# A change to a kernel

A Trainium2 kernel in raw Bass. Each change is traced through the code before it is run; then its result is given, and at the end why.

## The inputs

From the reference program:

~~~python
D_MODEL = 1024
BATCH = 1
SEQ = 256
DEPTH = 2
N_HEADS = 16
HEAD_DIM = D_MODEL // N_HEADS
D_FF = 4 * D_MODEL
N_A_LAYERS = DEPTH // 2
N_B_LAYERS = DEPTH - N_A_LAYERS
MOBA_BLOCK = 256
MOBA_TOPK = 3
MOBA_Q_CHUNK = 16
FOX_Q_BLOCK = 128
RMS_EPS = 1e-6
NEG_INF = -1e30
DEPTH_2 = 1
EXPAND = 2
D_MIX = EXPAND * D_MODEL
D_SSD = D_MIX // 2
D_MLA = D_MIX - D_SSD
SSD_HEAD_DIM = 64
SSD_HEADS = D_SSD // SSD_HEAD_DIM
SSD_GROUPS = 2
SSD_HPG = SSD_HEADS // SSD_GROUPS
SSD_STATE = 128
CONV_WIDTH = 4
CHUNK = 128
MLA_HEADS = 8
QK_NOPE = 64
QK_ROPE = 32
QK_DIM = QK_NOPE + QK_ROPE
V_HEAD = D_MLA // MLA_HEADS
Q_LORA = 384
KV_LORA = 256
ROPE_THETA = 10000.0
Q_BLOCK = 128
D_FF_2 = 2816
N_MOD = 9
EPS = 1e-6
D_CONV = D_SSD + 2 * SSD_GROUPS * SSD_STATE
IN_WIDTHS = (D_SSD, D_SSD, SSD_GROUPS * SSD_STATE, SSD_GROUPS * SSD_STATE,
             SSD_HEADS, Q_LORA, KV_LORA, QK_ROPE)
D_IN_PROJ = sum(IN_WIDTHS)
IN_SPLITS = tuple(int(v) for v in np.cumsum(IN_WIDTHS)[:-1])
def setup_inputs(seed=0):
    out = dict(first_inputs(seed))
    for name, value in second_inputs(seed + 1).items():
        if name != "x":
            out[name + "_2"] = value
    return out
def setup_inputs(seed=0):
    import zlib
    import numpy as np
    out = dict(_drawn_inputs(seed))
    spreads = {}
    factors = {'attn_norm': 8.0,
     'kv_norm': 8.0,
     'mlp_norm': 3.275,
     'final_norm': 2.708,
     'conv_b_2': 7.442,
     'd_skip_2': 7.442,
     'ssd_norm_w_2': 3.302,
     'q_norm_w_2': 8.0,
     'kv_norm_w_2': 3.142,
     'mla_norm_w_2': 3.257,
     'norm_ffn2_2': 3.438}
    for name, (base, spread) in spreads.items():
        noise = np.random.default_rng([zlib.crc32(name.encode()), seed]).standard_normal(out[name].shape)
        drawn = base * np.exp(spread * noise) if base else spread * noise
        out[name] = __import__('jax').numpy.asarray(drawn.astype(out[name].dtype))
    for name, factor in factors.items():
        out[name] = (out[name] * factor).astype(out[name].dtype)
    return out
~~~

## The kernel

This version passes the check below. Parts that the changes do not touch are left out, as marked.

~~~python
from contextlib import ExitStack
import numpy as np
import concourse.bass as bass
from concourse import mybir
ALU = mybir.AluOpType
ACT = mybir.ActivationFunctionType
AX_X = mybir.AxisListType.X
F32 = mybir.dt.float32
F32R = mybir.dt.float32r
I32 = mybir.dt.int32
U32 = mybir.dt.uint32
P = 128
S = 256
TT = S // P
D = 1024
CT = D // P
H = 16
DH = D // H
F1 = 4096
F2 = 2816
HM = 8
# ... lines 22 to 24 left out
VH = 128
# ... lines 26 to 29 left out
SEG = S + P
# ... lines 31 to 37 left out
U_V = 3
# ... lines 39 to 42 left out
WOVEN = 10
# ... lines 44 to 53 left out
U_Z = U_TAIL + 14
U_OUT = U_Z + 4
U_FFN2 = U_OUT + 8
# ... lines 57 to 63 left out
STAGES = ["attn0", "o0", "mlp0", "kv", "q", "o1", "mlp1", "ffn1", "mix", "lat", "mla", "ssd", "ffn2"]
PAIRS = {s: 3 if s == "lat" else 4 for s in STAGES}
PAIR0 = {s: sum(PAIRS[r] for r in STAGES[:i]) for i, s in enumerate(STAGES)}
TR_STAGES = [s for s in STAGES if s not in ("q", "o0", "o1")]
TR0 = {s: sum(PAIRS[r] for r in TR_STAGES[:i]) for i, s in enumerate(TR_STAGES)}
# ... lines 69 to 75 stand in the diff
          ("c_2", 8), ("conv_b_2", 12)]
ROWS_B = [("b_ada_2", 72), ("conv_w_2", 48)]
COL_A = {n: sum(k for _, k in ROWS_A[:i]) for i, (n, _) in enumerate(ROWS_A)}
COL_B = {n: sum(k for _, k in ROWS_B[:i]) for i, (n, _) in enumerate(ROWS_B)}
NA = sum(k for _, k in ROWS_A)
# ... lines 81 to 85 left out
def build(nc, t_in, out):
    g = t_in
    with ExitStack() as ctx:
# ... lines 89 to 96 left out
        xn = sb("xn", [P, TT, D])
# ... lines 98 to 103 left out
        work = sb("work", [P, 6 * SEG])
        stage = sb("stage", [P, 11264])
        gB = sb("gB", [P, D])
# ... lines 107 to 121 left out
        sums = sb("sums", [P, 8])
# ... lines 123 to 126 left out
        rs = sb("rs", [P, TT, H])
        rinv = sb("rinv", [P, TT, H])
# ... lines 129 to 135 left out
        ps = ctx.enter_context(nc.psum_tensor("ps", [P, 8, 512], F32))
# ... lines 137 to 153 left out
        xs = st[:, 4096:6144].rearrange("p (t n) -> p t n", t=TT)
# ... lines 155 to 161 left out
        mix_diag = st[:, 10240:11264].rearrange("p (c n) -> p c n", c=CT)
        sq_scratch = st[:, 9216:10240].rearrange("p (t n) -> p t n", t=TT)
# ... lines 164 to 219 left out
        exped = sem("exped")
        p_tr = sem("p_tr")
        p_copied = sem("p_copied")
        pv_done = sem("pv_done")
        o_ready = sem("o_ready")
# ... lines 225 to 236 left out
        gate_done = sem("gate_done")
# ... lines 238 to 284 left out
        y_done = sem("y_done")
        y_ready = sem("y_ready")
        ssd_sq = sem("ssd_sq")
        mla_sq = sem("mla_sq")
# ... lines 289 to 308 left out
        def bank(b, n=512):
            return ps[:, b, 0:n]
        def banks(b, n):
            return ps[:].rearrange("p b n -> p (b n)")[:, 512 * b:512 * b + n]
# ... lines 313 to 336 left out
        def _(sp):
            for t in range(TT):
                sp.dma_start(x[:, t], g["x"][0, t * P:(t + 1) * P, :]).then_inc(x_landed, 16)
            def load(n, s, src, land=None):
# ... lines 341 to 343 left out
                sp.dma_start(w_view(raw, s, kn, w), src).then_inc(w_landed[s], 16)
# ... lines 345 to 415 left out
            for t in range(TT):
                for v in range(2):
                    cols = slice(512 * v, 512 * v + 512)
                    sp.wait_ge(out_ready, 2 * t + v + 1)
                    sp.dma_start(out[0, t * P:(t + 1) * P, cols], x[:, t, cols]).then_inc(stored, 16)
            sp.wait_ge(stored, 32 * TT)
        @block.gpsimd
        def _(pool):
            G = nc.gpsimd
            n = [0]
            def link(ins):
                n[0] += 1
                ins.then_inc(pstep, 1)
                pool.wait_ge(pstep, n[0])
# ... lines 430 to 463 left out
            pool.wait_ge(pv_done, H)
# ... lines 465 to 467 left out
            pool.wait_ge(pv_done, 2 * H)
            fetch_part(ADA0, ADA1)
        @block.scalar
        def _(act):
# ... lines 472 to 488 left out
            def splits(upto):
                while done[0] <= upto:
                    split(done[0], slot(done[0]), unit_size(done[0]))
                    done[0] += 1
            def square(j):
                for t in range(TT):
# ... lines 495 to 498 left out
                    A.activation(xn[:, t], x[:, t], ACT.Square, accum_out=sums[:, t:t + 1]).then_inc(sq_done, 1)
            def gained(stage_name, dst, gain, shift=None, npairs=4, bank_of=TBANK, ntiles=CT, first=0):
                for j in range(first, npairs):
# ... lines 502 to 505 left out
                    for q in range(n):
                        c = 2 * j + q
                        src = ps[:, bank_of[j], q * S:(q + 1) * S]
                        if shift is None:
                            ins = A.activation(dst[:, c], src, ACT.Copy, scale=gain(c))
                        else:
                            ins = A.activation(dst[:, c], src, ACT.Identity, scale=gain(c), bias=shift(c))
                    ins.then_inc(in_hi, 1)
            def scale_rows(idx):
                act.wait_ge(r_ready, idx + 1)
                A.activation(xn[:, 1], x[:, 1], ACT.Copy, scale=newt[:, 2, 1:2]).then_inc(xn1_done, 1)
            def gate_copy(k, factor):
                act.wait_ge(gate_ps, k + 1)
                A.activation(gB[:], banks(0, D), ACT.Copy, scale=factor).then_inc(gate_done, 1)
            def part_squares(b, t):
                for v in range(2):
                    cols = slice(512 * v, 512 * v + 512)
                    act.wait_ge(x_part, 4 * b + 2 * t + v + 1)
                    ins = A.activation(fscr[:, 2 * t + v] if b == 0 else xn[:, t, cols], x[:, t, cols], ACT.Square, scale=D ** -0.5,
                                       accum_out=sums[:, 2 * t + v:2 * t + v + 1])
                if b == 0:
                    for v in range(2):
                        act.wait_ge(xg_part, 2 * t + v + 1)
                        ins = A.activation(fscr[:, 4 + 2 * t + v], xn[:, t, 512 * v:512 * v + 512], ACT.Square, scale=D ** -0.5,
                                           accum_out=sums[:, 4 + 2 * t + v:5 + 2 * t + v])
                ins.then_inc(sq_part, 1)
            def part_norm(b, ahead):
                for t in range(TT):
# ... lines 534 to 537 left out
                    cols = slice(512 * t, D)
                    A.activation(xn[:, t, cols], (xn if b == 0 else x)[:, t, cols], ACT.Copy,
                                 scale=newt[:, 2, t:t + 1]).then_inc(xn_act, 1)
            def plain(h0, j, dst):
                act.wait_ge(pv_done, h0 + 4 * (j + 1))
                A.activation(dst.rearrange("p c n -> p (c n)"), bank(4 + j % 2), ACT.Copy).then_inc(in_hi, 1)
            def head_exp(hg, h, src, scale):
                act.wait_ge(maxed, hg + 1)
                if h >= 2:
                    act.wait_ge(p_tr, hg - 1)
                b = h % 2
                A.activation(pb[:, b, 0:P], src(b)[:, 0:P], ACT.Exp, bias=nmx[:, b, 0:1], scale=scale,
                             accum_out=rs[:, 0, h:h + 1])
                A.activation(pb[:, b, P:SEG], src(b)[:, P:SEG], ACT.Exp, bias=nmx[:, b, 1:2], scale=scale,
                             accum_out=rs[:, 1, h:h + 1]).then_inc(exped, 1)
            def p_copy(hg, h):
                act.wait_ge(p_tr, hg + 1)
                if h >= 2:
                    act.wait_ge(pv_done, hg - 1)
                A.activation(pt[:, h % 2], bank(2 + h % 2, SEG), ACT.Copy).then_inc(p_copied, 1)
            def mla_heads(h0, scale):
                for h in range(HM):
                    head_exp(h0 + h, h, lambda b: bank(b, SEG), scale)
                    if h == 1:
# ... lines 562 to 569 stand in the diff
                if u >= 2:
                    act.wait_ge(conv_out, u - 1)
                for q in range(2):
                    c = 2 * u + q
                    ins = A.activation(conv_buf(u)[:, q], ps[:, X_BANK[u], q * S:(q + 1) * S], ACT.Identity,
# ... lines 575 to 580 left out
            def kv_copy(half):
                act.wait_ge(w_used, U_KV[half] + 1)
                src = banks(0, 768).rearrange("p (h n) -> p h n", h=4)
                A.activation(ktok[:, 0].rearrange("p (h n) -> p h n", h=HM)[:, 4 * half:4 * half + 4, 0:NOPE],
                             src[:, :, 0:NOPE], ACT.Copy)
                A.activation(vm[:, 0].rearrange("p (h n) -> p h n", h=HM)[:, 4 * half:4 * half + 4],
                             src[:, :, NOPE:192], ACT.Copy).then_inc(mq_tok, 1)
            def block_heads(n0, h0, att):
                def p_exp(h):
                    head_exp(h0 + h, h, lambda b: bank(b, SEG), DH ** -0.5)
                splits(n0 + U_V + 5)
                p_exp(0)
                p_exp(1)
                tok_copy(att, 4, vt[:, 0])
                for h in range(H):
                    p_copy(h0 + h, h)
                    if h % 2 == 0 and h < WOVEN:
# ... lines 598 to 607 stand in the diff
                act.wait_ge(r_ready, idx + 1)
                A.activation(dst, banks(b0, dst.shape[1]), ACT.Copy, scale=newt[:, 2, 0:1]).then_inc(tok_copied, 1)
            def chunk(cs, used_units, b, silu, buf):
                cs1 = cs + 1
                act.wait_ge(w_used, used_units)
# ... lines 613 to 615 left out
                if silu:
                    A.activation(hr, bank(b), ACT.Silu).then_inc(gated, 1)
                    act.wait_ge(h_sq, cs1)
                    A.activation(hh[:, buf].rearrange("p c n -> p (c n)"), hs, ACT.Copy).then_inc(h_hi, 1)
                else:
                    A.activation(hr, bank(b), ACT.Relu).then_inc(gated, 1)
                    act.wait_ge(gated, cs1)
                    A.activation(hh[:, buf].rearrange("p c n -> p (c n)"), hr, ACT.Square).then_inc(h_hi, 1)
            def mlp(n0, c0):
                def body(i):
                    for j in range(MLP_BODY):
                        chunk(i * MLP_BODY + (c0 + j), up_end(n0, i, j, 2, MLP_BODY), 4 + j, False, j)
# ... lines 628 to 634 left out
                chunk(c0 + CH1 - 1, n0 + 2 * (CH1 - 1), 4, False, 0)
            def swiglu(n0, c0):
                def body(i):
                    for j in range(FFN_BODY):
# ... lines 639 to 642 left out
                        chunk(i * FFN_BODY + (c0 + j), used, 4 + 2 * j, True, j)
# ... lines 644 to 654 left out
                chunk(c0 + CH2 - 1, n0 + 3 * (CH2 - 1) + 1, 4, True, 0)
            col = lambda tab, cols, name, off=0: (lambda c: tab[:, cols[name] + off + c:cols[name] + off + c + 1])
            def load_rows(tbl, names, row0):
                for name, k in names:
                    v = g[name]
                    src = {1: lambda: v.rearrange("(r n) -> r n", n=P),
# ... lines 661 to 663 left out
                    act.dma_start(rows[row0[name]:row0[name] + k, tbl, :], src).then_inc(landed_, 16)
# ... lines 665 to 721 left out
            A.activation(tail[:, 0], banks(0, TAILW), ACT.Copy).then_inc(tail_act, 1)
            act.wait_ge(tail_act, 1)
            act.wait_ge(tail_dve, 1)
            for t in range(TT):
                A.activation(xn[:, t, 0:QL], tail[:, t, CQ0:CQ0 + QL], ACT.Square, accum_out=sums[:, t:t + 1])
                ins = A.activation(xn[:, t, QL:QL + KVL], tail[:, t, CKV0:CKV0 + KVL], ACT.Square,
                                   accum_out=sums[:, 2 + t:3 + t])
# ... lines 729 to 747 left out
            A.activation(qtok[:, 0], banks(0, 768), ACT.Copy).then_inc(mq_tok, 1)
# ... lines 749 to 764 left out
            A.activation(xs[:, 0], banks(0, D), ACT.Copy).then_inc(xs_tok, 1)
            conv_silu(5)
            splits(U_Z + 3)
            act.wait_ge(w_used, U_Z + 2)
            A.activation(z[:, :, 0:512], ps[:, 6:8], ACT.Silu).then_inc(z_done, 1)
            act.wait_ge(mqk_T, 2)
            for b in range(4):
                ins = A.activation(qTm[0:QK, 2 * b:2 * b + 2], ps[0:QK, b].rearrange("p (h n) -> p h n", h=2), ACT.Copy)
# ... lines 773 to 785 stand in the diff
            act.wait_ge(r_ready, 3)
            A.activation(xn[:, 1], xn[:, 1], ACT.Copy, scale=newt[:, 2, 1:2]).then_inc(mla_act, 1)
            act.wait_ge(ac_done, 1)
            for h in range(H):
                act.wait_ge(row_ps, h + 1)
                if h >= 2:
                    act.wait_ge(dec_m, h - 1)
                b = h % 2
                A.activation(tb[:, b, 0:S], bank(b, S), ACT.Exp, bias=nac[:, 0, h:h + 1])
# ... lines 795 to 800 stand in the diff
                act.wait_ge(y_ready, t + 1)
                for gr in range(2):
                    ins = A.activation(xn[:, t, 512 * gr:512 * gr + 512], xs[:, t, 512 * gr:512 * gr + 512],
                                       ACT.Square, accum_out=sums[:, 2 * t + gr:2 * t + gr + 1])
                ins.then_inc(ssd_sq, 1)
            splits(U_OUT + 4)
# ... lines 807 to 810 left out
            gate_copy(2, 0.5)
# ... lines 812 to 815 left out
        def _(dve):
# ... lines 817 to 819 left out
            def link(ins):
                n[0] += 1
                ins.then_inc(dstep, 1)
                dve.wait_ge(dstep, n[0])
# ... lines 824 to 830 left out
            def splits(upto):
                while done[0] <= upto:
                    split(done[0], slot(done[0]), unit_size(done[0]))
                    done[0] += 1
            norms = [0]
            def rstd(cols, width, ready=None):
                m, guess, y, p = (newt[:, k, 0:cols] for k in range(4))
                link(V.tensor_scalar(m, sums[:, 0:cols], 1.0 / width, EPS, ALU.mult, ALU.add))
                link(V.tensor_scalar(guess.bitcast(U32), m.bitcast(U32), 1, None, ALU.logical_shift_right))
                link(V.tensor_scalar(y.bitcast(I32), guess.bitcast(I32), -1.0, float(0x5F3759DF), ALU.mult, ALU.add))
                for step in range(3):
                    link(V.scalar_tensor_tensor(p, y, -0.5, m, ALU.mult, ALU.mult))
                    link(V.tensor_tensor(p, p, y, ALU.mult))
                    ins = V.scalar_tensor_tensor(y, p, 1.5, y, ALU.add, ALU.mult)
# ... lines 845 to 860 left out
            def norm(j):
                dve.wait_ge(sq_done, 2 * j + 2)
                r = rstd(2, D, r_ready)
                V.tensor_scalar(xn[:, 0], x[:, 0], r[:, 0:1], None, ALU.mult).then_inc(xn_done, 1)
            def flat(a):
                return a.rearrange("p c n -> p (c n)")
            def gained(stage_name, hi, lo, gain, shift=None, npairs=4, bank_of=TBANK, ntiles=CT, first=0):
                for j in range(first, npairs):
                    dve.wait_ge(in_hi, PAIR0[stage_name] + j + 1)
                    for q in range(min(2, ntiles - 2 * j)):
                        c = 2 * j + q
                        src = ps[:, bank_of[j], q * S:(q + 1) * S]
                        if shift is None:
                            ins = V.scalar_tensor_tensor(lo[:, c], src, gain(c), hi[:, c].bitcast(F32),
                                                         ALU.mult, ALU.subtract)
                        else:
                            if j >= 2 and q == 0:
                                dve.wait_ge(in_ready, PAIR0[stage_name] + j - 1)
                            ins = V.tensor_scalar(tmp2[:, j % 2, q * S:(q + 1) * S], src, gain(c), shift(c),
                                                  ALU.mult, ALU.add)
                    if shift is not None:
                        link(ins)
                        ins = V.tensor_tensor(flat(lo[:, 2 * j:2 * j + 2]), tmp2[:, j % 2],
                                              flat(hi[:, 2 * j:2 * j + 2]).bitcast(F32), ALU.subtract)
                    ins.then_inc(in_ready, 1)
            def plain(stage_name, j, hi, lo):
                dve.wait_ge(in_hi, PAIR0[stage_name] + j + 1)
                V.tensor_tensor(flat(lo), bank(4 + j % 2), flat(hi).bitcast(F32), ALU.subtract).then_inc(in_ready, 1)
            def qk_copy(n0, m):
                dve.wait_ge(w_used, n0 + QK_POS[m] + 1)
                dst, quad = (qx if m % 2 else kx), m // 2
                for odd, heads_ in ((0, even_heads), (1, odd_heads)):
                    r = rB[DH * odd:DH * odd + DH].unsqueeze(1).to_broadcast([DH, 2, S])
                    ins = V.tensor_tensor(heads_(dst, quad), qk_half(m, odd), r, ALU.mult)
                ins.then_inc(qk_copied, 1)
            def tok_copy(idx, b0, dst):
                dve.wait_ge(w_used, TOK_END[idx])
                V.tensor_scalar(dst, banks(b0 + 2, dst.shape[1]), newt[:, 2, 1:2], None, ALU.mult).then_inc(tok_copied2, 1)
            def head_max(hg, h, src, scale):
                b = h % 2
                V.reduce_max(mx[:, b, 0:1], src[:, 0:P], AX_X)
                link(V.reduce_max(mx[:, b, 1:2], src[:, P:SEG], AX_X))
# ... lines 903 to 918 stand in the diff
                def p_max(h):
                    dve.wait_ge(scored, h0 + h + 1)
                    head_max(h0 + h, h, bank(h % 2, SEG), scale)
                def normalise(h):
                    dve.wait_ge(exped, h0 + h + 1)
                    link(V.reciprocal(rinv[:, :, h:h + 1], rs[:, :, h:h + 1]))
                    w = pb[:, h % 2]
                    V.tensor_scalar(w[:, 0:P], w[:, 0:P], rinv[:, 0, h:h + 1], None, ALU.mult)
                    V.tensor_scalar(w[:, P:SEG], w[:, P:SEG], rinv[:, 1, h:h + 1], None,
                                    ALU.mult).then_inc(p_normed, 1)
                splits(n0 + U_V + 5)
                p_max(0)
                p_max(1)
# ... lines 932 to 951 stand in the diff
                    dve.wait_ge(scored, h0 + h + 1)
                    head_max(h0 + h, h, bank(h % 2, SEG), scale)
                    if h == 1:
                        splits(U_OUT + 1)
                        dve.wait_ge(w_used, U_Z + 4)
# ... lines 957 to 967 stand in the diff
                    for q in range(2):
                        acc = conv_buf(u)[:, q, k:S]
                        ins = V.scalar_tensor_tensor(acc, ps[:, X_BANK[u], q * S:(q + 1) * S - k], conv_w(3 - k, 2 * u + q),
                                                     acc, ALU.mult, ALU.add)
# ... lines 972 to 979 left out
            def residual(idx):
                for t in range(TT):
                    residual_wait(idx, t)
                    for v, done_ in ((0, x_half), (1, x_ready)):
                        xv = x[:, t, v * 512:v * 512 + 512]
                        V.tensor_tensor(xv, xv, bank(2 * t + v), ALU.add).then_inc(done_, 1)
            def scaled_residual_halves(idx, k):
                for t in range(TT):
                    residual_wait(idx, t)
                    for v, done_ in ((0, x_half), (1, x_ready)):
                        xv = x[:, t, v * 512:v * 512 + 512]
                        V.scalar_tensor_tensor(xv, bank(2 * t + v), rsq[:, k, t:t + 1], xv,
                                               ALU.mult, ALU.add).then_inc(done_, 1)
            def rsqrt(t, parts):
# ... lines 994 to 998 left out
                link(V.tensor_scalar(z.bitcast(I32), guess.bitcast(I32), -1.0, float(0x5F3759DF), ALU.mult, ALU.add))
                V.tensor_scalar(q2, m, 0.0625, None, ALU.mult)
                link(V.tensor_scalar(w, z, z, m, ALU.mult, ALU.mult))
                link(V.scalar_tensor_tensor(z, w, -3.0, z, ALU.add, ALU.mult))
                link(V.tensor_scalar(w, z, z, q1, ALU.mult, ALU.mult))
                link(V.scalar_tensor_tensor(z, w, -3.0, z, ALU.add, ALU.mult))
                V.tensor_scalar(guess, z, -0.125, None, ALU.mult)
                link(V.tensor_scalar(w, z, z, q2, ALU.mult, ALU.mult))
                return V.scalar_tensor_tensor(y, w, -3.0, guess, ALU.add, ALU.mult)
            def part_rstd(b, t):
                def mean(m):
                    a0, a1 = (sums[:, 2 * t + v:2 * t + v + 1] for v in range(2))
                    if b == 0:
                        g0, g1 = (sums[:, 4 + 2 * t + v:5 + 2 * t + v] for v in range(2))
                        e = newt[:, 1, 2 + t:3 + t]
                        V.tensor_scalar(e, a0, a1, EPS, ALU.add, ALU.mult)
                        link(V.tensor_scalar(m, g0, g1, EPS * EPS, ALU.add, ALU.add))
                        link(V.tensor_scalar(m, m, e, None, ALU.add))
                    else:
                        link(V.tensor_scalar(m, a0, a1, EPS, ALU.add, ALU.add))
# ... lines 1019 to 1024 left out
            def gained_parts(idx, k):
                for t in range(TT):
                    residual_wait(idx, t)
                    for v in range(2):
                        xv = x[:, t, v * 512:v * 512 + 512]
                        V.scalar_tensor_tensor(xv, bank(2 * t + v), rsq[:, k, t:t + 1], xv,
                                               ALU.mult, ALU.add).then_inc(x_part, 1)
                    dve.wait_ge(nb_landed, 16)
                    for v in range(2):
                        cols = slice(v * 512, v * 512 + 512)
                        dve.wait_ge(x_part, 2 * t + v + 1)
                        V.tensor_tensor(xn[:, t, cols], x[:, t, cols], nB[:, cols], ALU.mult).then_inc(xg_part, 1)
# ... lines 1037 to 1072 left out
            def gated_part(idx, b, t):
                residual_wait(idx, t)
                n0 = n[0]
                for v in range(2):
                    cols = slice(v * 512, v * 512 + 512)
                    n[0] += 1
                    V.tensor_tensor(xn[:, t, cols], gB[:, cols], bank(2 * t + v), ALU.mult).then_inc(dstep, 1)
                for v in range(2):
                    cols = slice(v * 512, v * 512 + 512)
                    dve.wait_ge(dstep, n0 + v + 1)
                    V.tensor_tensor(x[:, t, cols], x[:, t, cols], xn[:, t, cols], ALU.add).then_inc(x_part, 1)
# ... lines 1084 to 1088 left out
            def chunk(cs, b, silu, buf):
# ... lines 1090 to 1092 left out
                if silu:
                    V.tensor_tensor(hs, hr, bank(b + 1), ALU.mult).then_inc(h_sq, 1)
# ... lines 1095 to 1099 left out
            def mlp(n0, c0, b0, nb):
                def body(i, with_ada=True):
                    k = 0
                    for j in range(MLP_BODY):
                        chunk(i * MLP_BODY + (c0 + j), 4 + j, False, j)
                        for q in range(2):
                            u = n0 + 2 * j + 2 + q
                            split(u + 2 * MLP_BODY * i if isinstance(i, int) else (u, i), slot(u))
                            for _ in range((2, 1, 1)[j] if q else (0, 2, 2)[j]):
                                if with_ada:
                                    ada_add(i + b0, k)
# ... lines 1111 to 1117 left out
                chunk(c0 + CH1 - 1, 4, False, 0)
                ada_out(b0, nb)
            def swiglu(n0, c0):
                def body(i):
                    for j in range(FFN_BODY):
# ... lines 1123 to 1125 left out
                        chunk(i * FFN_BODY + (c0 + j), 4 + 2 * j, True, j)
# ... lines 1127 to 1137 left out
                chunk(c0 + CH2 - 1, 4, True, 0)
            def ada_add(b, c):
# ... lines 1140 to 1145 left out
                else:
                    dve.wait_ge(a_sum, b * CT + c)
                    V.scalar_tensor_tensor(aacc, v, cact[:, c:c + 1], aacc, ALU.mult, ALU.add).then_inc(a_sum, 1)
            def ada_out(b0, count):
                w0 = COL_B["b_ada_2"] + CT * b0
                dve.wait_ge(a_red, b0 + count)
                V.tensor_tensor(modT[:].rearrange("p k n -> p (k n)")[:, CT * b0:CT * (b0 + count)],
                                     ps[:, 7, CT * b0:CT * (b0 + count)], vB[:, w0:w0 + CT * count], ALU.add).then_inc(a_out, 1)
                dve.wait_ge(a_out, 1 if b0 == 0 else 2)
            def modulation(k, normw):
                w0 = COL_A[normw]
                V.scalar_tensor_tensor(mgain[:, k], modT[:, k, CT:2 * CT], 1.0, vA[:, w0:w0 + CT],
                                       ALU.add, ALU.mult).then_inc(mod_done, 1)
            def gate_diag(k, dst=diag):
# ... lines 1160 to 1168 stand in the diff
                dve.wait_ge(sp_one, k)
                link(V.scalar_tensor_tensor(sm[:, 1], sm[:, 3], -1.0, sm[:, 2], ALU.add, ALU.subtract))
                link(V.reciprocal(sm[:, 6], sm[:, 3]))
                link(V.tensor_tensor(sm[:, 1], sm[:, 1], sm[:, 6], ALU.mult))
                dve.wait_ge(sp_ln, k)
# ... lines 1174 to 1183 left out
            V.tensor_copy(vA[:, 0:na], bank(1, na)).then_inc(vecs, 1)
# ... lines 1185 to 1192 left out
            qk_copy(U_ATT0, 0)
# ... lines 1194 to 1198 left out
            qk_copy(U_ATT0, 1)
            splits(4)
            qk_copy(U_ATT0, 2)
# ... lines 1202 to 1204 left out
            V.tensor_tensor(selr[:], ident[:, 0:H], ident[:, 32:32 + H], ALU.add).then_inc(sel_done, 1)
# ... lines 1206 to 1251 left out
            dve.wait_ge(gate_done, 1)
# ... lines 1253 to 1257 left out
            V.tensor_copy(tail[:, 1], banks(2, TAILW)).then_inc(tail_dve, 1)
# ... lines 1259 to 1272 left out
            V.tensor_scalar(sm[:, 3], sm[:, 2], 1.0, None, ALU.add).then_inc(sp_one, 1)
# ... lines 1274 to 1281 left out
            V.tensor_copy(qtok[:, 1], banks(2, 768)).then_inc(mq_tok2, 1)
# ... lines 1283 to 1300 left out
            def kv_copy(half):
                dve.wait_ge(w_used, U_KV[half] + 1)
                src = banks(2, 768).rearrange("p (h n) -> p h n", h=4)
                V.tensor_copy(kt4[:, 1, 4 * half:4 * half + 4, 0:NOPE], src[:, :, 0:NOPE])
                V.tensor_copy(vm[:, 1].rearrange("p (h n) -> p h n", h=HM)[:, 4 * half:4 * half + 4],
                              src[:, :, NOPE:192]).then_inc(mq_tok2, 1)
# ... lines 1307 to 1313 left out
            link(V.scalar_tensor_tensor(sm[:, 1], sm[:, 3], -1.0, sm[:, 2], ALU.add, ALU.subtract))
            link(V.reciprocal(sm[:, 6], sm[:, 3]))
# ... lines 1316 to 1318 left out
            link(V.scalar_tensor_tensor(sm[:, 5], sm[:, 0], 0.0, sm[:, 4], ALU.max, ALU.add))
            dve.wait_ge(al_exp, 1)
            V.scalar_tensor_tensor(by_t(sm[:, 6]), by_t(sm[:, 5]), -1.0,
                                   aexp[:].unsqueeze(1).to_broadcast([P, TT, H]), ALU.mult, ALU.mult).then_inc(ssd_in, 1)
# ... lines 1323 to 1325 left out
            for k, (u, w) in enumerate(((u1, 1), (u2, 0), (u2, 1), (u1, 0))):
                ins = V.tensor_tensor(r4[k], u, sc[:, w], ALU.mult)
            link(ins)
            for t in range(TT):
                wide = [a[:, t:t + 1].to_broadcast([P, HM, 16]) for a in r4]
                V.tensor_tensor(kt4[:, t, :, NOPE:NOPE + 16], wide[0], wide[1], ALU.subtract)
                ins = V.tensor_tensor(kt4[:, t, :, NOPE + 16:QK], wide[2], wide[3], ALU.add)
# ... lines 1333 to 1337 left out
            V.tensor_copy(xs[:, 1], banks(2, D)).then_inc(xs_tok2, 1)
# ... lines 1339 to 1348 left out
            for t in range(TT):
                ins = V.tensor_tensor(by_head(xdt[:, t]), by_head(xs[:, t]),
                                      by_t(sm[:, 5])[:, t].unsqueeze(2).to_broadcast([P, H, DH]), ALU.mult)
            ins.then_inc(xdt_done, 1)
            dve.wait_ge(xdt_done, 1)
            for t in range(TT):
                ins = V.tensor_tensor(by_head(xs[:, t]), by_head(xs[:, t]),
                                hb[:, 3].unsqueeze(2).to_broadcast([P, H, DH]), ALU.mult)
            link(ins)
            splits(U_OUT)
            mla_heads(2 * H, QK ** -0.5)
            dve.wait_ge(cb_ps, 1)
            for gr in range(2):
                V.tensor_copy(cb[:, gr], bank(gr, SEG))
            V.tensor_scalar(sm[:, 7], bank(2, TT * H), -1.0, None, ALU.mult).then_inc(ac_done, 1)
            V.tensor_copy(rowf[0:H, 0:S], ps[0:H, 3, 0:S])
# ... lines 1365 to 1377 stand in the diff
                if h >= 2:
                    dve.wait_ge(y_done, h - 1)
                V.tensor_tensor(pb[:, h % 2], tb[:, h % 2], cb[:, h // CT], ALU.mult).then_inc(dec_m, 1)
                if 1 <= h <= 4:
                    gained("mla", bh, bl, gcol("mla_norm_w_2"), first=h - 1, npairs=h, bank_of=MLA_BANK)
                if h in (10, 12):
# ... lines 1384 to 1389 stand in the diff
                add_half(t, 1).then_inc(y_ready, 1)
            dve.wait_ge(ssd_sq, 2)
            r = rstd(4, 512)
            for t in range(TT):
                for gr in range(2):
                    half = xs[:, t, 512 * gr:512 * gr + 512]
                    ins = V.tensor_scalar(half, half, r[:, 2 * t + gr:2 * t + gr + 1], None, ALU.mult)
                ins.then_inc(y_ready, 1)
            splits(U_OUT + 4)
# ... lines 1399 to 1405 left out
            dve.wait_ge(gate_done, 3)
            dve.wait_ge(nb_landed, 32)
            for t in range(TT):
                gated_part(6, PART["out"], t)
                part_rstd(PART["out"], t)
                for v in range(2):
                    cols = slice(v * 512, v * 512 + 512)
                    V.scalar_tensor_tensor(x[:, t, cols], x[:, t, cols], newt[:, 2, t:t + 1], nB[:, cols],
                                           ALU.mult, ALU.mult).then_inc(out_ready, 1)
        @block.tensor
        def _(pe):
# ... lines 1417 to 1492 left out
            def d_units(n0, count, b0, xh, xl, stage_name=None, width=D, start=True):
                for u in range(count):
                    d_unit(n0 + u, slot(n0 + u), b0, 2, width, xh, xl, 2 * u, start and u == 0, u == count - 1,
                           stage_name)
            def transposes(src, ready, bank_of=TBANK, ntiles=CT, before=None):
                for t in range(TT):
                    if isinstance(ready[t], tuple):
                        pe.wait_ge(*ready[t])
                    for c in range(ntiles):
# ... lines 1502 to 1506 left out
                        ins = T.transpose(o, src[:, t, c * P:(c + 1) * P], ident[:])
# ... lines 1508 to 1516 left out
            def part_T(b):
                pe.wait_ge(xn_act, 2 * b + 1)
                for _ in range(3):
                    for c in range(CT):
                        T.transpose(ps[:, TBANK[c // 2], (c % 2) * S:(c % 2) * S + P], xn[:, 0, c * P:(c + 1) * P],
                                    ident[:])
                transposes(xn, [(xn_act, 2 * b + 1), {0: (xn_dve, b + 1), 4: (xn_act, 2 * b + 2)}])
            def mla_heads(h0):
                def weights_T(h):
                    pe.wait_ge(exped, h0 + h + 1)
                    if h >= 2:
                        pe.wait_ge(p_copied, h0 + h - 1)
# ... lines 1529 to 1531 left out
                def values(h):
                    pe.wait_ge(p_copied, h0 + h + 1)
                    half, hc = divmod(h, HM // 2)
                    if h == 0:
                        pe.wait_ge(z_done, 1)
                    elif hc == 0:
                        pe.wait_ge(z_raw, 1)
# ... lines 1539 to 1547 stand in the diff
                        mla_score(h + 2).then_inc(scored, 1)
                    if h:
                        values(h - 1)
                values(HM - 1)
            def block_heads(n0, h0, att, stage_name, qh, ql):
                def score(h):
                    if h >= 2:
                        pe.wait_ge(exped, h0 + h - 1)
# ... lines 1556 to 1558 left out
                def weights_T(h):
                    pe.wait_ge(p_normed, h0 + h + 1)
                    if h >= 2:
                        pe.wait_ge(p_copied, h0 + h - 1)
# ... lines 1563 to 1567 left out
                def values(h):
                    pe.wait_ge(p_copied, h0 + h + 1)
                    if h >= 8 and h % 4 == 0:
                        pe.wait_ge(in_ready, PAIR0[stage_name] + h // 4 - 1)
                    r = slice(DH * (h % 2), DH * (h % 2) + DH)
                    c = (h % 4) // 2
                    o = ps[r, 4 + (h // 4) % 2, c * S:(c + 1) * S]
                    pth, v = pt[:, h % 2], [vt[:, t, h * DH:(h + 1) * DH] for t in range(TT)]
                    T.matmul(o, v[0], pth[:, 0:S], start=True, stop=False)
                    T.matmul(o[:, P:S], v[1], pth[:, S:SEG], start=False, stop=True).then_inc(pv_done, 1)
# ... lines 1578 to 1589 left out
                d_unit(n0 + U_V + 3, slot(n0 + U_V + 3), 4, 2, D, ah, al, 6, False, True)
                for h in range(H):
                    if h < WOVEN:
# ... lines 1593 to 1623 left out
            def gate_rows(k, b, src=diag):
                pe.wait_ge(diag_done, k + 1)
                for q in range(2):
                    ins = T.matmul(bank(b[q]), cum[:, P:S],
                                   src[:, 4 * q:4 * q + 4].rearrange("p c n -> p (c n)"), start=True, stop=True)
                ins.then_inc(gate_ps, 1)
# ... lines 1630 to 1635 left out
            def mlp(n0, c0, stage_name, b0, nb):
# ... lines 1637 to 1640 left out
                def body(i, ada=True):
                    st_ = isinstance(i, int)
                    for j in range(MLP_BODY):
# ... lines 1644 to 1652 left out
                        pe.wait_ge(h_ready, i * MLP_BODY + (c0 + j + 1))
# ... lines 1654 to 1665 left out
                pe.wait_ge(h_ready, c0 + CH1)
                last_d_unit(n0 + N_MLP - 1, slot(n0 + N_MLP - 1), hh[:, 0], hl[:, 0], 0)
            def swiglu(n0, c0, stage_name, gates):
# ... lines 1669 to 1674 left out
                def body(i):
                    st_ = isinstance(i, int)
                    for j in range(FFN_BODY):
# ... lines 1678 to 1684 left out
                        pe.wait_ge(h_ready, i * FFN_BODY + (c0 + j + 1))
# ... lines 1686 to 1688 left out
                pe.wait_ge(gate_done, gates)
# ... lines 1690 to 1759 left out
            def heads_T(src):
                for h in range(HM):
                    for t in range(TT):
                        ins = T.transpose(ps[0:QK, h // 2, (h % 2) * S + t * P:(h % 2) * S + (t + 1) * P],
                                          src[:, t, h * QK:(h + 1) * QK], ident[:])
# ... lines 1765 to 1769 left out
            transposes(xn, [(lat_done, 1)] * TT, [0, 1, 2], 5)
# ... lines 1771 to 1808 left out
            for gr in range(2):
                b_g, c_g = bc[:, gr], bc[:, 2 + gr]
                T.matmul(ps[:, gr, 0:S], b_g[:, 0:P], c_g, start=True, stop=True)
                T.matmul(ps[:, gr, S:SEG], b_g[:, P:S], c_g[:, P:S], start=True, stop=True)
            a = sm[:, 6].rearrange("p (t h) -> p t h", t=TT)
            T.matmul(ps[:, 2, 0:H], cum[:, 0:P], a[:, 0], start=True, stop=True)
            T.matmul(ps[:, 2, H:2 * H], cum[:, P:S], a[:, 0], start=True, stop=False)
# ... lines 1816 to 1823 stand in the diff
            pe.wait_ge(xdt_done, 1)
            pe.wait_ge(sel_done, 1)
            def decay_rows(h):
                if h >= 2:
                    pe.wait_ge(dec_exp, h - 1)
                o = bank(h % 2, SEG)
                T.matmul(o, selr[:, h:h + 1].to_broadcast([P, P]), rowc[:], start=True, stop=False)
                T.matmul(outer_blocks(o), identr[:], maskt[:].unsqueeze(1).to_broadcast([P, 2, P]), start=False,
# ... lines 1832 to 1834 left out
            for h in range(H):
                pe.wait_ge(dec_m, h + 1)
                if h + 2 < H:
                    decay_rows(h + 2)
                half, hc = divmod(h, 8)
                if h == 0:
                    pe.wait_ge(gate_done, 2)
                elif hc == 0:
# ... lines 1843 to 1851 stand in the diff
            transposes(xs, [(y_ready, TT + t + 1) for t in range(TT)])
            d_unit(U_OUT + 3, slot(U_OUT + 3), 0, 2, D, bh, bl, 6, False, False)
            for u in range(4, 6):
                d_unit(U_OUT + u, slot(U_OUT + u), 0, 2, D, ah, al, 2 * u - 8, False, False, "ssd")
            last_pair((U_OUT + 6, slot(U_OUT + 6), ah, al, 4), (U_OUT + 7, slot(U_OUT + 7), ah, al, 6),
                      [(in_ready, PAIR0["ssd"] + 3), (in_ready, PAIR0["ssd"] + 4)])
            pe.wait_ge(x_part, 4 * PART["ffn2"] + 2)
            gate_rows(2, (0, 1))
# ... lines 1860 to 1883 left out
~~~

## The check

Each version is built for the chip and then run in the instruction-level simulator with its race detector on. The run must end, and the outputs must be finite and agree with the reference within bounds. A version can fail by a data race, a semaphore race, a deadlock, NaN or inf, wrong values, a read of memory that it has not written, or a refusal by the build. The simulator fills memory that was never written with NaN and refuses most reads of bytes that still belong to an earlier tile. The race detector takes semaphore waits and drains, with what follows from them, as order. Queue order serves between TensorE's matmuls and transposes, except in the row-tile case below; on another engine it does not order a compute instruction's write after an earlier compute instruction's read, whatever the distance. It also counts as data races, when nothing orders them, two engines on one PSUM bank and 32-partition quadrant, reads included; two matmuls from different row tiles of one tiling mode into one bank and quadrant; and two Pool instructions in which different Q7 cores both read or both write the same 16 partitions, the cores being counted from each operand's start partition. A wait on an engine's compute instruction covers its earlier compute instructions. Most reads of SBUF or PSUM bytes last written under another tensor's name are refused, padding included.

## Change 1, to the kernel above

~~~diff
--- before.py
+++ after.py
@@ -69,7 +69,9 @@
 TR0["q"] = TR0["kv"]
 NORMS = ["attn0", "mlp0", "kv", "mlp1", "final", "ffn1", "mix", "ffn2", "out"]
 TBANK = [4, 6, 5, 7]
-MLA_BANK = [4, 5, 2, 3]
+MLA_BANK = [4, 7, 2, 3]
+O_PARTS = [(0, 4), (4, 7), (7, 8)]
+Y_BANK = [[5, 6], [4, 7]]
 PART = {"ffn1": 0, "mix": 1, "ffn2": 2, "out": 3}
 ROWS_A = [("attn_norm", 16), ("mlp_norm", 16), ("kv_norm", 8), ("norm_ffn1_2", 8), ("norm_mix_2", 8),
           ("norm_ffn2_2", 8), ("ssd_norm_w_2", 8), ("mla_norm_w_2", 8), ("q_norm_w_2", 3), ("kv_norm_w_2", 2),
@@ -562,8 +564,6 @@
                         splits(U_OUT + 1)
                     if h:
                         p_copy(h0 + h - 1, h - 1)
-                    if h == 5:
-                        splits(U_OUT + 2)
                 p_copy(h0 + HM - 1, HM - 1)
             def conv_tap0(u):
                 act.wait_ge(w_used, U_X[u] + 1)
@@ -598,10 +598,9 @@
                         splits(n0 + U_V + 6 + h // 2)
                     if h + 2 < H:
                         p_exp(h + 2)
-                    if h == WOVEN + 2:
-                        splits(n0 + U_V + 11)
                     if h >= 5 and h % 4 == 1:
                         plain(h0, h // 4 - 1, hh[:, h // 4 - 1])
+                splits(n0 + U_V + 11)
                 plain(h0, 3, ah[:, 6:8])
             def tok_copy(idx, b0, dst):
                 act.wait_ge(w_used, TOK_END[idx])
@@ -773,13 +772,13 @@
             ins.then_inc(mqk_copied, 1)
             splits(U_OUT)
             mla_heads(2 * H, QK ** -0.5)
-            for half in range(2):
-                if half:
-                    act.wait_ge(mla_sq, 1)
+            for k, (lo, hi) in enumerate(O_PARTS):
+                if k:
+                    act.wait_ge(mla_sq, k)
                 for t in range(TT):
-                    act.wait_ge(o_ready, 2 * half + t + 1)
-                    ins = A.activation(sq_scratch[:, t], xn[:, t, 512 * half:512 * half + 512], ACT.Square,
-                                       accum_out=sums[:, 2 * half + t:2 * half + t + 1])
+                    act.wait_ge(o_ready, 2 * k + t + 1)
+                    ins = A.activation(sq_scratch[:, t, 0:(hi - lo) * VH], xn[:, t, lo * VH:hi * VH], ACT.Square,
+                                       accum_out=sums[:, 2 * k + t:2 * k + t + 1])
                 ins.then_inc(mla_sq, 1)
             act.wait_ge(row_f, 2)
             A.activation(rowc[0:H], rowf[0:H], ACT.Copy).then_inc(crow_hi, 1)
@@ -795,6 +794,7 @@
                 A.activation(tb[:, b, S:SEG], ps[:, b, S:SEG], ACT.Exp, bias=nac[:, 1, h:h + 1]).then_inc(dec_exp, 1)
                 if 1 <= h <= 4:
                     gained("mla", bh, col(vA, COL_A, "mla_norm_w_2"), first=h - 1, npairs=h, bank_of=MLA_BANK)
+            splits(U_OUT + 2)
             act.wait_ge(z_raw, 1)
             A.activation(z[:, :, 512:D], z[:, :, 512:D], ACT.Silu).then_inc(z_done, 1)
             for t in range(TT):
@@ -903,16 +903,16 @@
                 if h >= 2:
                     dve.wait_ge(exped, hg - 1)
                 V.tensor_scalar(nmx[:, b], mx[:, b], -scale, None, ALU.mult).then_inc(maxed, 1)
-            def o_half(hg, count, half):
-                dve.wait_ge(exped, hg)
-                hs_ = slice(half * count // 2, (half + 1) * count // 2)
-                link(V.reciprocal(rinv[:, :, hs_], rs[:, :, hs_]))
-                dve.wait_ge(pv_done, hg)
-                w = D // count
+            def o_part(h0, lo, hi):
+                dve.wait_ge(exped, h0 + hi)
+                link(V.reciprocal(rinv[:, :, lo:hi], rs[:, :, lo:hi]))
+                dve.wait_ge(pv_done, h0 + hi)
+                half, n = lo // (HM // 2), (hi - lo) * VH
+                src = lambda t: ps[:, 7, t * VH:t * VH + VH] if hi == HM else ps[:, 6 - 2 * half + t, 0:n]
                 for t in range(TT):
-                    V.tensor_tensor(xn[:, t, half * 512:half * 512 + 512].rearrange("p (h n) -> p h n", n=w),
-                                    bank(6 - 2 * half + t).rearrange("p (h n) -> p h n", n=w),
-                                    rinv[:, t, hs_].unsqueeze(2).to_broadcast([P, count // 2, w]),
+                    V.tensor_tensor(xn[:, t, lo * VH:hi * VH].rearrange("p (h n) -> p h n", n=VH),
+                                    src(t).rearrange("p (h n) -> p h n", n=VH),
+                                    rinv[:, t, lo:hi].unsqueeze(2).to_broadcast([P, hi - lo, VH]),
                                     ALU.mult).then_inc(o_ready, 1)
             def block_heads(n0, h0, att, stage_name):
                 scale = DH ** -0.5
@@ -932,20 +932,21 @@
                 normalise(0)
                 tok_copy(att, 4, vt[:, 1])
                 for h in range(H):
+                    if h == WOVEN - 1:
+                        qk_copy(n0, 3 + h // 2)
                     if h < WOVEN:
                         normalise(h + 1)
                     if h % 2 == 0 and h < WOVEN:
                         splits(n0 + U_V + 6 + h // 2)
-                    if h % 2 == 1 and h < WOVEN:
+                    if h % 2 == 1 and h < WOVEN - 1:
                         qk_copy(n0, 3 + h // 2)
                     if h + 2 < H:
                         p_max(h + 2)
                     if WOVEN <= h < H - 1:
                         normalise(h + 1)
-                    if h == WOVEN + 3:
-                        splits(n0 + U_V + 11)
-                    if h >= 5 and h % 4 == 1:
+                    if h >= 6 and h % 4 == 2:
                         plain(stage_name, h // 4 - 1, hh[:, h // 4 - 1], hl[:, h // 4 - 1])
+                splits(n0 + U_V + 11)
                 plain(stage_name, 3, ah[:, 6:8], al[:, 6:8])
             def mla_heads(h0, scale):
                 for h in range(HM):
@@ -957,11 +958,9 @@
                         V.tensor_copy(z[:, :, 512:D], ps[:, 4:6]).then_inc(z_raw, 1)
                     if h == 3:
                         gate_diag(1, mix_diag)
-                    if h == 5:
-                        splits(U_OUT + 2)
-                    if h == HM // 2 + 2:
-                        o_half(h0 + HM // 2, HM, 0)
-                o_half(h0 + HM, HM, 1)
+                    if h >= HM - 2:
+                        o_part(h0, *O_PARTS[h - HM + 2])
+                o_part(h0, *O_PARTS[2])
             def conv_taps(u):
                 dve.wait_ge(conv0, u + 1)
                 for k in range(1, 4):
@@ -1160,9 +1159,9 @@
                 V.tensor_tensor(dst, ident[:].unsqueeze(1).to_broadcast([P, CT, P]),
                                 modT[:, k, 2 * CT:3 * CT].unsqueeze(2).to_broadcast([P, CT, P]),
                                 ALU.mult).then_inc(diag_done, 1)
-            def gate_copy(k, b0, factor):
+            def gate_copy(k, factor):
                 dve.wait_ge(gate_ps, k + 1)
-                V.tensor_scalar(gB[:], banks(b0, D), factor, None, ALU.mult).then_inc(gate_done, 1)
+                V.tensor_scalar(gB[:], banks(5, D), factor, None, ALU.mult).then_inc(gate_done, 1)
             def log1p(k):
                 dve.wait_ge(sp_exp, k)
                 V.tensor_scalar(sm[:, 3], sm[:, 2], 1.0, None, ALU.add).then_inc(sp_one, 1)
@@ -1365,13 +1364,15 @@
             V.tensor_copy(rowf[0:H, S:SEG], ps[0:H, 3, P:S]).then_inc(row_f, 1)
             dve.wait_ge(mla_sq, 2)
             link(V.tensor_tensor(sums[:, 0:2], sums[:, 0:2], sums[:, 2:4], ALU.add))
+            dve.wait_ge(mla_sq, 3)
+            link(V.tensor_tensor(sums[:, 0:2], sums[:, 0:2], sums[:, 4:6], ALU.add))
             r = rstd(2, D, r_ready)
             V.tensor_scalar(xn[:, 0], xn[:, 0], r[:, 0:1], None, ALU.mult).then_inc(mla_done, 1)
             rows_lo(1)
-            gate_copy(1, 6, 1.0)
+            gate_copy(1, 1.0)
             def add_half(t, v):
                 cols = slice(512 * v, 512 * v + 512)
-                link(V.tensor_tensor(xs[:, t, cols], xs[:, t, cols], bank(6 - 2 * v + t), ALU.add))
+                link(V.tensor_tensor(xs[:, t, cols], xs[:, t, cols], bank(Y_BANK[v][t]), ALU.add))
                 return V.tensor_tensor(xs[:, t, cols], xs[:, t, cols], z[:, t, cols], ALU.mult)
             for h in range(H):
                 dve.wait_ge(dec_exp, h + 1)
@@ -1384,6 +1385,7 @@
                     if h == 10:
                         dve.wait_ge(z_done, 1)
                     add_half((h - 10) // 2, 0)
+            splits(U_OUT + 2)
             dve.wait_ge(y_done, H)
             dve.wait_ge(z_done, 2)
             for t in range(TT):
@@ -1539,9 +1541,13 @@
                     cols = slice(hc * VH, (hc + 1) * VH)
                     pth = pt[:, h % 2]
                     v = [vm[:, t, h * VH:(h + 1) * VH] for t in range(TT)]
-                    T.matmul(ps[:, 6 - 2 * half, cols], pth[:, 0:P], v[0], start=True, stop=True)
-                    T.matmul(ps[:, 7 - 2 * half, cols], pth[:, P:S], v[0], start=True, stop=False)
-                    T.matmul(ps[:, 7 - 2 * half, cols], pth[:, S:SEG], v[1], start=False, stop=True).then_inc(pv_done, 1)
+                    o = [ps[:, 6 - 2 * half + t, cols] for t in range(TT)]
+                    if h == HM - 1:
+                        pe.wait_ge(o_ready, 2)
+                        o = [ps[:, 7, t * VH:t * VH + VH] for t in range(TT)]
+                    T.matmul(o[0], pth[:, 0:P], v[0], start=True, stop=True)
+                    T.matmul(o[1], pth[:, P:S], v[0], start=True, stop=False)
+                    T.matmul(o[1], pth[:, S:SEG], v[1], start=False, stop=True).then_inc(pv_done, 1)
                 for h in range(HM):
                     weights_T(h)
                     if h + 2 < HM:
@@ -1816,8 +1822,8 @@
             T.matmul(ps[:, 2, H:2 * H], cum[:, 0:P], a[:, 1], start=False, stop=True)
             T.matmul(ps[0:H, 3, 0:S], a[:, 0], cum[:], start=True, stop=False)
             T.matmul(ps[0:H, 3, P:S], a[:, 1], cum[:, 0:P], start=False, stop=True).then_inc(cb_ps, 1)
-            pe.wait_ge(o_ready, 2)
-            gate_rows(1, (6, 7), mix_diag)
+            pe.wait_ge(o_ready, 4)
+            gate_rows(1, (5, 6), mix_diag)
             pe.wait_ge(row_f, 2)
             transposes(xn, [(mla_done, 1), (mla_act, 1)], MLA_BANK)
             pe.wait_ge(crow_done, 1)
@@ -1843,9 +1849,9 @@
                     pe.wait_ge(in_ready, PAIR0["mla"] + 2)
                 cols = slice(hc * DH, (hc + 1) * DH)
                 m_, v = pb[:, h % 2], [xdt[:, t, h * DH:(h + 1) * DH] for t in range(TT)]
-                T.matmul(ps[:, 6 - 2 * half, cols], m_[:, 0:P], v[0], start=True, stop=True)
-                T.matmul(ps[:, 7 - 2 * half, cols], m_[:, P:S], v[0], start=True, stop=False)
-                T.matmul(ps[:, 7 - 2 * half, cols], m_[:, S:SEG], v[1], start=False, stop=True).then_inc(y_done, 1)
+                T.matmul(ps[:, Y_BANK[half][0], cols], m_[:, 0:P], v[0], start=True, stop=True)
+                T.matmul(ps[:, Y_BANK[half][1], cols], m_[:, P:S], v[0], start=True, stop=False)
+                T.matmul(ps[:, Y_BANK[half][1], cols], m_[:, S:SEG], v[1], start=False, stop=True).then_inc(y_done, 1)
             pe.wait_ge(in_ready, PAIR0["mla"] + 4)
             for u in range(3):
                 d_unit(U_OUT + u, slot(U_OUT + u), 0, 2, D, bh, bl, 2 * u, u == 0, False)
~~~

### Trace

1. The diff, hunk by hunk.
- Constants: `MLA_BANK` becomes [4, 7, 2, 3]; new `O_PARTS` (0,4), (4,7), (7,8); new `Y_BANK` [[5,6],[4,7]].
- ACT `mla_heads`: `splits(U_OUT + 2)` leaves h == 5.
- ACT `block_heads`: `splits(n0 + U_V + 11)` moves behind the loop.
- ACT squares: three parts; `sq_scratch`, `sums[:, 0:6]`, `o_ready` up to 6, `mla_sq` up to 3.
- ACT: `splits(U_OUT + 2)` after the decay loop.
- DVE `o_part` replaces `o_half`; banks 6/7, 4/5, 7.
- DVE `block_heads`: `qk_copy` at h = 9 moves earlier, `plain` moves to h = 6, 10, 14, the split moves behind the loop.
- DVE `mla_heads`: `o_part` at h = 6, h = 7 and after; the split is removed.
- DVE `gate_copy`: fixed `banks(5, D)`.
- DVE: a second add into `sums`; `add_half` reads `Y_BANK`.
- DVE: `splits(U_OUT + 2)` before `y_done, H`.
- PE `values`: head 7 goes to bank 7 after `o_ready` 2.
- PE: `o_ready` 4, `gate_rows(1, (5, 6))`; SSD output into `Y_BANK`.

2. MLA values on PE, h0 = 32. Heads 0–3 write banks 6 (t=0) and 7 (t=1); heads 4–6 write banks 4 and 5, columns 0:384; head 7 writes bank 7, columns 0:128 and 128:256. Does head 7 overwrite part 0 while DVE reads it? `pe.wait_ge(o_ready, 2)` follows both part-0 reads. Inside bank 7, `o[0]` has start and stop in one matmul, then the `o[1]` group opens. The Trainium skill, "PSUM — Partial Sum Buffer", states that a first matmul clears the written bits of the bank and not the data, so columns 0:128 keep their finished result.

3. `o_part` by hand. Part (0,4): `exped` 36, `pv_done` 36, half 0, n = 512, banks 6, 7; `o_ready` 1, 2. Part (4,7): `exped` 39, `pv_done` 39, half 1, n = 384, banks 4, 5, into `xn[:, t, 512:896]`; `o_ready` 3, 4. Part (7,8): `pv_done` 40, `ps[:, 7, t*128:t*128+128]` into `xn[:, t, 896:1024]`; `o_ready` 5, 6. The columns agree with step 2. One PSUM input per instruction, fp32, written to SBUF. The local `n` shadows the counter only inside `o_part`; `link` uses the list of the enclosing block. While DVE reads banks 4 and 5, `values(7)` writes bank 7: no shared bank.

4. A cycle in the MLA tail? DVE at h = 7 does `head_max` first (`maxed` 40), then needs `pv_done` 39. PE runs `weights_T(7)` (needs `exped` 40), then `values(6)` (needs `p_copied` 39). ACT runs `head_exp(7)` on `maxed` 40 and `p_tr` 38, then `p_copy(6)` on `p_tr` 39 and `pv_done` 37. All are met without part 1. `values(7)` needs `o_ready` 2, raised at DVE h = 6 on `pv_done` 36. The chain ends.

5. Squares. Part k waits `mla_sq` k before rewriting `sq_scratch`, and `o_ready` 2k+t+1 before reading `xn`. Shapes: 512, 384, 128 on both sides. `sums` columns 0–5 lie inside `[P, 8]`. DVE adds 2:4 after `mla_sq` 2 while ACT may write 4:6: disjoint bytes. It adds 4:6 after `mla_sq` 3. Earlier users of columns 4–5 are the `part_squares` of b = 0, stages before; the latent squares use 0–3. `xn[:, 0]` is rescaled after `mla_sq` 3; `xn[:, 1]` on ACT after `r_ready` 3, which follows it. The later SSD squares into `sums[:, 0:4]` wait `y_ready`, raised by DVE after `rstd`.

6. Gate rows into banks 5 and 6. Bank 5 was last read by part 1 (`o_ready` 4), bank 6 by part 0; `pe.wait_ge(o_ready, 4)` covers both. Part 2 reads bank 7 meanwhile, a third bank. `banks(5, D)` is flat columns 2560:3584, banks 5 and 6. The only printed DVE call is `gate_copy(1, 1.0)`; the two ACT calls use their own function.

7. MLA transposes into banks 4, 7, 2, 3. Bank 4 holds c = 0, 1 and bank 7 holds c = 2, 3. t = 0 waits `mla_done` 1, a DVE increment after all three parts, so the reads of banks 4 and 7 are covered. Banks 2 and 3 are covered by `pe.wait_ge(row_f, 2)`. DVE `gate_copy` comes after `mla_done` and reads 5 and 6, which the transposes no longer touch.

8. SSD output. Heads 0–7 write banks 5, 6 after `pe.wait_ge(gate_done, 2)`, the increment of `gate_copy(1, ...)`. In that time ACT and DVE `gained` read banks 4, 7, 2, 3, and `decay_rows` uses 0, 1. Heads 8–15 write banks 4, 7 after `in_ready, PAIR0["mla"] + 2`: pairs j = 0 and 1 are those banks, and DVE's read follows ACT's through `in_hi`. `add_half(t, 0)` at h = 10 and 12 follows `y_done` 9, so heads 0–7 are complete; the outputs of PE's remaining heads then go to 4 and 7 only. `add_half(t, 1)` follows `y_done` 16. `transposes(xs, ...)` into `TBANK` waits `y_ready` 3, after all four adds.

9. The moved `splits(U_OUT + 2)`. `U_OUT + 1` is still split at h == 1, so one unit moves. Does anything need unit `U_OUT + 2` before its new place? Its consumer is `d_unit(U_OUT + u, ...)` for u = 2, after PE's SSD loop. ACT splits after its decay loop, DVE after its 16 products; neither position waits on a `d_unit`. ACT's following `Silu` raises `z_done` 2, which DVE waits for only after its own split. The removed blocks carry only the waits inside `split`, which move with the call. The body of `split` and the load waits are left out.

10. `block_heads` on DVE. At h = 9, `qk_copy(n0, 7)` now precedes `normalise(10)`; the condition `h < WOVEN - 1` removes the old call, so the count of `qk_copied` is unchanged. It waits `w_used` for its projection. `normalise(10)` feeds `weights_T(10)`; PE's order within h < 10 is left out (lines 1593–1623), and this is the one place where a cycle could hide. `normalise(9)` was already issued at h = 8, so `p_normed` through head 9 is available to PE.

11. `plain` at h = 6: needs `in_hi` from ACT's `plain` at h = 5, which waits `pv_done` h0+4. ACT at h = 5 first does `p_exp(7)`, needing `p_max(7)` from DVE h = 5. PE `values(8)` waits `in_ready` +1. It needs `normalise(8)` at DVE h = 7, after `plain` at h = 6. Likewise `values(12)` waits +2, raised at h = 10, before `normalise(12)` at h = 11. j = 0, 1, 2 come at h = 6, 10, 14, j = 3 after the loop; banks alternate 4, 5 under the same waits. The split of `n0 + U_V + 11` behind the loop is a later unit; no printed PE line inside the head loop uses it at h ≥ 10.

12. Weighing. No printed line leaves a bank shared by two engines or a wait unmet. The riskiest new access is head 7's write into bank 7 between DVE's part-0 read and part-2 read, closed by `pe.wait_ge(o_ready, 2)` and `dve.wait_ge(pv_done, h0 + hi)`. The remaining risk is a deadlock from the moved `qk_copy` or splits through lines left out. The forecast is a pass.

Verdict before the run: it passes the check (chance of passing: 80 in 100).

### Result

The version passed the check.

## Why change 1 passed

A near version failed with a data race:

~~~text
PsumBankConflict: PSUM bank conflict (core 0): DVE READ(ps) and the earlier PE WRITE(ps) both use PSUM bank 4, partitions 0-31, and nothing orders them: the earlier instruction is PE instruction #5975 and engine DVE is only synchronized with PE instructions through #5974.
Prior Instruction I-9191 :  PE Matmult wait:S[p_copied]>=40 out=[dt.float32@ps_set+2432:[[4096, 128], [1, 128]]] in=[dt.float32@stage_set+7040:[[11264, 128], [1, 128]], dt.float32@work_set+1920:[[2304, 128], [1, 128]]] start_tensor_calc=True stop_tensor_calc=True tile_size=(128, 128) tile_position=(0, 0) 
[cut]
~~~

From that version to this one (the hunks that bear on the fault; 5 others are left out):

~~~diff
--- before.py
+++ after.py
@@ -907,8 +908,9 @@
                 link(V.reciprocal(rinv[:, :, lo:hi], rs[:, :, lo:hi]))
                 dve.wait_ge(pv_done, h0 + hi)
-                half, c0 = divmod(lo, HM // 2)
+                half, n = lo // (HM // 2), (hi - lo) * VH
+                src = lambda t: ps[:, 7, t * VH:t * VH + VH] if hi == HM else ps[:, 6 - 2 * half + t, 0:n]
                 for t in range(TT):
                     V.tensor_tensor(xn[:, t, lo * VH:hi * VH].rearrange("p (h n) -> p h n", n=VH),
-                                    ps[:, 6 - 2 * half + t, c0 * VH:(c0 + hi - lo) * VH].rearrange("p (h n) -> p h n", n=VH),
+                                    src(t).rearrange("p (h n) -> p h n", n=VH),
                                     rinv[:, t, lo:hi].unsqueeze(2).to_broadcast([P, hi - lo, VH]),
                                     ALU.mult).then_inc(o_ready, 1)
@@ -1540,7 +1542,11 @@
                     pth = pt[:, h % 2]
                     v = [vm[:, t, h * VH:(h + 1) * VH] for t in range(TT)]
-                    T.matmul(ps[:, 6 - 2 * half, cols], pth[:, 0:P], v[0], start=True, stop=True)
-                    T.matmul(ps[:, 7 - 2 * half, cols], pth[:, P:S], v[0], start=True, stop=False)
-                    T.matmul(ps[:, 7 - 2 * half, cols], pth[:, S:SEG], v[1], start=False, stop=True).then_inc(pv_done, 1)
+                    o = [ps[:, 6 - 2 * half + t, cols] for t in range(TT)]
+                    if h == HM - 1:
+                        pe.wait_ge(o_ready, 2)
+                        o = [ps[:, 7, t * VH:t * VH + VH] for t in range(TT)]
+                    T.matmul(o[0], pth[:, 0:P], v[0], start=True, stop=True)
+                    T.matmul(o[1], pth[:, P:S], v[0], start=True, stop=False)
+                    T.matmul(o[1], pth[:, S:SEG], v[1], start=False, stop=True).then_inc(pv_done, 1)
                 for h in range(HM):
                     weights_T(h)
~~~

The exposed place is the split of the second MLA half. DVE's part (4, 7) reads banks 4 and 5 after `dve.wait_ge(pv_done, h0 + hi)`, which is 32 + 7 = 39. Head 7 is then still outstanding.

The near version left head 7 at `ps[:, 6 - 2 * half, cols]`: bank 4, columns 384:512. The message shows that matmul: it waits `p_copied` ≥ 40 and writes offset 2432 = 4 × 512 + 384. DVE is synchronized only through the instruction before it. That instruction is the last matmul of `values(6)`, which raises `pv_done` 39. The DVE read is cut from the message; the printed read of bank 4 behind that wait is part (4, 7) at t = 0, columns 0:384.

The deciding rule comes from the check and from the Trainium skill, "PSUM — Partial Sum Buffer". Two engines on one bank and quadrant collide even at disjoint columns, which on trn2 raises an error and corrupts reads. In the original kernel that matmul was protected because `o_half` waited for `pv_done` 40 before reading banks 4 and 5.

This version sends head 7 to `ps[:, 7, t * VH:t * VH + VH]`. `pe.wait_ge(o_ready, 2)` puts that write after part (0, 4) has read banks 6 and 7. Part (7, 8) reads it after `pv_done` 40. This version on a chip: not run.

The trace in hindsight. Steps 2 and 3 decided it: head 7 in bank 7 behind `pe.wait_ge(o_ready, 2)`, "no shared bank" with part (4, 7). 

Several steps rested on left-out lines. Step 4 used the unprinted `p_tr` increments. Step 6 counts two ACT calls of `gate_copy`, of which one is printed. Steps 7 and 8 took the counts `row_f` 2 and `gate_done` 2 on trust, since the first increment of each is left out. Step 9 used the body of `split`. Steps 10 and 11 used PE's head loop, and step 11 argued from the absence of a printed use. Step 5's `r_ready` 3 is taken on trust.

The pass settles, for the simulator, the open doubts about a deadlock from the moved `qk_copy` and the moved splits.

To carry over. When a PSUM evacuation is split to start before the last producer finishes, list the banks that the remaining matmuls write. A bank and quadrant shared with the early read conflict even at disjoint columns, unless a wait orders the two.
